# A change to a kernel

A Trainium2 kernel in Tile for eight cores. Each change is traced through the code before it is run; then its result is given, and at the end why.

## The inputs

From the reference program:

~~~python
D_MODEL = 1024
BATCH = 1
SEQ = 256
DEPTH = 2
N_MIXERS = 4
RMS_EPS = 1e-6
HEAD_DIM = 64
N_BUCKETS = 32
MAX_DISTANCE = 1024
N_BIAS_HEADS = D_MODEL // HEAD_DIM
POOL_WINDOWS = (2, 4, 8, 16)
N_POOL_GROUPS = len(POOL_WINDOWS)
POOL_GROUP = D_MODEL // N_POOL_GROUPS
DIL_PAIRS = ((128, 1), (512, 4), (2048, 16))
DIL_HEADS = D_MODEL // HEAD_DIM
DIFF_HEADS = D_MODEL // (2 * HEAD_DIM)
Q_BLOCK = 128
GQA_Q_HEADS = D_MODEL // HEAD_DIM
GQA_KV_HEADS = 4
GQA_WINDOW = 128
D_FF = 7 * D_MODEL // 2
N_EXPERTS = 8
TOP_K = 2
kernel_name = "hybrid_interleaved_encoder"
_drawn_inputs = setup_float32
def setup_float32(seed: int = 0) -> dict:
    key = jax.random.key(0)
    ks = jax.random.split(key, 24)
    f32 = jnp.float32
    def nrm(k, shape, scale):
        return jax.random.normal(k, shape, f32) * scale
    n_a = len(range(0, DEPTH, N_MIXERS))
    n_b = len(range(1, DEPTH, N_MIXERS))
    n_c = len(range(2, DEPTH, N_MIXERS))
    n_d = len(range(3, DEPTH, N_MIXERS))
    n_f = len(range(0, DEPTH, 2))
    n_m = len(range(1, DEPTH, 2))
    D = D_MODEL
    n_dil = len(DIL_PAIRS)
    gqa_cols = (GQA_Q_HEADS + 2 * GQA_KV_HEADS) * HEAD_DIM
    return {
        "x": nrm(ks[0], (BATCH, SEQ, D), 1.0),
        "rel_bias": nrm(ks[1], (N_BUCKETS, N_BIAS_HEADS), 0.5),
        "norm_mix": 1.0 + nrm(ks[2], (DEPTH, D), 0.1),
        "norm_ffn": 1.0 + nrm(ks[3], (DEPTH, D), 0.1),
        "norm_final": 1.0 + nrm(ks[4], (D,), 0.1),
        "a_w_in": nrm(ks[5], (n_a, D, D), D ** -0.5),
        "a_w_group": nrm(ks[6], (n_a, N_POOL_GROUPS, POOL_GROUP, POOL_GROUP), POOL_GROUP ** -0.5),
        "a_scale": 1.0 + nrm(ks[7], (n_a, D), 0.1),
        "a_w_out": nrm(ks[8], (n_a, D, D), D ** -0.5),
        "b_w_in": nrm(ks[9], (n_b, D, n_dil * 3 * DIL_HEADS * HEAD_DIM), D ** -0.5),
        "b_w_out": nrm(ks[10], (n_b, DIL_HEADS * HEAD_DIM, D), (DIL_HEADS * HEAD_DIM) ** -0.5),
        "c_w_in": nrm(ks[11], (n_c, D, 3 * D), D ** -0.5),
        "c_lambda": nrm(ks[12], (n_c, 4, HEAD_DIM), 0.1),
        "c_subln": 1.0 + nrm(ks[13], (n_c, 2 * HEAD_DIM), 0.1),
        "c_w_out": nrm(ks[14], (n_c, D, D), D ** -0.5),
        "d_w_in": nrm(ks[15], (n_d, D, gqa_cols), D ** -0.5),
        "d_sink": nrm(ks[16], (n_d, GQA_Q_HEADS), 1.0),
        "d_w_out": nrm(ks[17], (n_d, GQA_Q_HEADS * HEAD_DIM, D), (GQA_Q_HEADS * HEAD_DIM) ** -0.5),
        "f_w_gate_up": nrm(ks[18], (n_f, D, 2 * D_FF), D ** -0.5),
        "f_w_down": nrm(ks[19], (n_f, D_FF, D), D_FF ** -0.5),
        "m_router": nrm(ks[20], (n_m, D, N_EXPERTS), D ** -0.5),
        "m_w_gate_up": nrm(ks[21], (n_m, N_EXPERTS, D, 2 * D_FF), D ** -0.5),
        "m_w_down": nrm(ks[22], (n_m, N_EXPERTS, D_FF, D), D_FF ** -0.5),
    }
def setup_float32(seed=0):
    import zlib
    import numpy as np
    out = dict(_drawn_inputs(seed))
    spreads = {}
    factors = {}
    for name, (base, spread) in spreads.items():
        noise = np.random.default_rng([zlib.crc32(name.encode()), seed]).standard_normal(out[name].shape)
        drawn = base * np.exp(spread * noise) if base else spread * noise
        out[name] = __import__('jax').numpy.asarray(drawn.astype(out[name].dtype))
    for name, factor in factors.items():
        out[name] = (out[name] * factor).astype(out[name].dtype)
    return out
def setup_inputs():
    return {k: jnp.asarray(v).astype(jnp.bfloat16) for k, v in setup_float32(0).items()}
~~~

## The kernel

This version passes the check below.

~~~python
import math
import numpy as np
import ml_dtypes
import concourse.bass as bass
from concourse import mybir
BF = mybir.dt.bfloat16
F32 = mybir.dt.float32
ALU = mybir.AluOpType
ACT = mybir.ActivationFunctionType
AX = mybir.AxisListType
GROUPS = [list(range(8))]
EPS = 1e-6
NS = 96
NEG = -1e30
def input_shard_spec():
    ax = ("core_a", "core_b", "hbm")
    return {
        "a_w_in": (None, None, ax),
        "a_w_group": (None, ("core_a", "core_b"), "hbm", None),
        "a_scale": (None, ("core_a", "core_b")),
        "a_w_out": (None, ("core_a", "core_b"), None),
        "b_w_out": (None, ax, None),
        "f_w_down": (None, ax, None),
        "m_w_gate_up": (None, ax, None, None),
        "m_w_down": (None, ax, None, None),
        "rel_bias": (None, ax),
    }
def _tok_of_pos():
    pos = np.arange(256)
    a, b, i = pos // 64, (pos // 16) % 4, pos % 16
    return 16 * i + 4 * b + a
def _bucket(rel):
    half, max_exact = 16, 8
    n = np.abs(rel)
    big = max_exact + (
        np.log(np.maximum(n, 1).astype(np.float32) / np.float32(max_exact))
        / np.float32(math.log(1024 / max_exact)) * np.float32(half - max_exact)
    ).astype(np.int32)
    big = np.minimum(big, half - 1)
    return np.where(rel > 0, half, 0) + np.where(n < max_exact, n, big)
def _constants():
    bf = ml_dtypes.bfloat16
    tok = _tok_of_pos()
    c = {}
    pm = np.zeros((8, 128, 2, 256), np.float32)
    for core in range(8):
        w = (2, 4, 8, 16)[core // 2]
        for pos in range(256):
            s = tok[pos]
            lo, hi = max(s - w // 2, 0), min(s + w - w // 2, 256)
            col = np.zeros(256, np.float32)
            col[lo:hi] = 1.0 / (hi - lo)
            col[s] -= 1.0
            pm[core, :, :, pos] = 32 * col.reshape(2, 128).T
    c["pm"] = pm.astype(bf)
    mask = np.zeros((128, 2, 512), np.float32)
    for t in range(2):
        q = np.arange(128) + 128 * t
        k = np.arange(256)
        kt = np.arange(128) + 128 * t
        mask[:, t, 0:256] = np.where(np.abs(tok[k][None] - tok[q][:, None]) <= 64, 0, NEG)
        mask[:, t, 256:384] = np.where(kt[None] // 64 == q[:, None] // 64, 0, NEG)
        mask[:, t, 384:512] = np.where(kt[None] // 16 == q[:, None] // 16, 0, NEG)
    c["mask"] = mask.astype(bf)
    oh = np.zeros((32, 512), np.float32)
    m = np.arange(511)
    oh[_bucket(m - 255), m] = 1.0
    c["oh"] = oh.astype(bf)
    perm = np.zeros((256, 256), np.float32)
    perm[255 - tok, np.arange(256)] = 1.0
    c["perm"] = perm.reshape(2, 128, 256).transpose(1, 0, 2).astype(bf)
    idx = np.arange(128)
    pack = np.zeros((128, 448), np.float32)
    pack[:, 0:128] = np.eye(128)
    pack[:, 128:256] = idx[:, None] < idx[None]
    pack[:, 256:384] = (idx[:, None] % 16 == idx[None] % 16) / 1024.0
    for p in range(128):
        pack[p, 384 + p % 16] = 1.0
        pack[p, 416 + 16 + p % 16] = 1.0
    c["pack"] = pack.astype(bf)
    return c
def kernel(tc, ins, outs):
    nc = tc.nc
    out = outs[0]
    consts = {k: nc.inline_tensor(v, name="k_" + k) for k, v in _constants().items()}
    scratch = nc.dram_tensor("hankel", [2, 512], BF)
    from contextlib import ExitStack
    with ExitStack() as es:
        cpool = es.enter_context(tc.sbuf_pool(name="cpool", bufs=1))
        gu = es.enter_context(tc.sbuf_pool(name="gu", bufs=1))
        xp = es.enter_context(tc.sbuf_pool(name="xp", bufs=1))
        wk = es.enter_context(tc.sbuf_pool(name="wk", bufs=2))
        ps = es.enter_context(tc.psum_pool(name="ps", bufs=5))
        nm = es.enter_context(tc.psum_pool(name="nm", bufs=1))
        recv = [xp.tile([128, 1024], BF, name=f"recv{t}") for t in range(2)]
        hall = [xp.tile([128, 8, 128], BF, name=f"hall{t}") for t in range(2)]
        hN = [xp.tile([128, 8, 128], BF, name=f"hN{t}") for t in range(2)]
        gcol = xp.tile([128, 2], F32, name="gcol")
        shared = [t[:] for t in (*recv, *hall, *hN, gcol)]
        def load(shape, dt, src, name, pool, eng=None):
            t = pool.tile(shape, dt, name=name)
            (eng or nc.sync).dma_start(out=t[:], in_=src)
            return t
        queue, spare = [], [0.0]
        DEP = mybir.DependencyInfo(mybir.DependencyClass.Sync, mybir.DependencyReason.DATA)
        def stream(dst, src, us):
            queue.append((dst, src, us))
        def release(us, after=None):
            us += spare[0]
            while queue and queue[0][2] <= us:
                dst, src, t = queue.pop(0)
                d = nc.sync.dma_start(out=dst, in_=src)
                if after is not None:
                    tc.add_manual_dep(d.ins, after.ins.name, DEP, reason="window")
                    after = None
                us -= t
            spare[0] = min(us, 0.8)
        ET = mybir.EngineType
        with (tc.collective(replica_groups=GROUPS, shared_outs=shared, sems=17) as cc,
              tc.manual_schedule(engines={ET.PE, ET.Activation, ET.DVE, ET.Pool, ET.SP})):
            early1, early2 = ExitStack(), ExitStack()
            ep = early1.enter_context(tc.sbuf_pool(name="ep", bufs=1))
            e2 = early2.enter_context(tc.sbuf_pool(name="e2", bufs=1, side="right"))
            ones = cpool.tile([128, 128], BF, name="ones")
            nc.vector.memset(ones[:], 1.0)
            half = cpool.tile([128, 2], F32, name="half")
            nc.vector.memset(half[:], -0.5)
            tab = cpool.tile([128, 2], F32, name="tab")
            nc.scalar.activation(out=tab[:], in_=half[:], func=ACT.Exp)
            xs = ep.tile([128, 2, 1024], BF, name="xs")
            nc.sync.dma_start(out=xs[:, 0, :], in_=ins["x"][0, 0:128, :])
            nc.sync.dma_start(out=xs[:, 1, :], in_=ins["x"][0, 128:256, :])
            pack = load([128, 448], BF, consts["pack"][:], "pack", cpool)
            idb, lt, sel = pack[:, 0:128], pack[:, 128:256], pack[:, 384:448].rearrange("p (h m) -> p h m", h=2)
            small = ep.tile([10, 128], BF, name="small")
            nc.scalar.dma_start(out=small[0:8, :], in_=ins["norm_mix"][0].rearrange("(k p) -> k p", p=128))
            nc.scalar.dma_start(out=small[8:10, :], in_=ins["a_scale"][0].rearrange("(k p) -> k p", p=128))
            rb = load([32, 2], BF, ins["rel_bias"][:, :], "rb", ep, nc.scalar)
            oh = load([32, 512], BF, consts["oh"][:], "oh", ep, nc.scalar)
            pid = nc.sync.partition_id()
            pm = load([128, 2, 256], BF, consts["pm"][bass.ds(pid, 1)][0], "pm", ep)
            win = load([128, 8, 128], BF, ins["a_w_in"][0].rearrange("(k p) c -> p k c", p=128), "win", ep)
            perm = load([128, 2, 256], BF, consts["perm"][:], "perm", ep)
            wgr = load([128, 256], BF, ins["a_w_group"][0, 0], "wgr", ep)
            wao = ep.tile([128, 2, 1024], BF, name="wao")
            for o in range(2):
                nc.sync.dma_start(out=wao[:, o, :], in_=ins["a_w_out"][0, o * 128:(o + 1) * 128, :])
            xob = ep.tile([128, 2, 128], BF, name="xob")
            xr = ins["x"][0].rearrange("(p b t s) (j f) -> t b s j p f", p=16, b=4, t=2, s=2, j=8)
            core_b = pid % 4
            core_a = pid // 4
            for t in range(2):
                nc.sync.dma_start(out=xob[:, t, :], in_=xr[t][bass.ds(core_b, 1), bass.ds(core_a, 1)][0, 0])
            gn = []
            for i, v in enumerate((ins["norm_ffn"][0], ins["norm_mix"][1], ins["norm_ffn"][1], ins["norm_final"][:])):
                t = cpool.tile([128, 128], BF, name=f"gn{i}")
                nc.sync.dma_start(out=t[:], in_=v.rearrange("(j f) -> j f", j=8).unsqueeze(1).to_broadcast([8, 16, 128]))
                gn.append(t)
            mask = load([128, 2, 512], BF, consts["mask"][:], "mask", ep)
            fgu = ep.tile([128, 8, 2, 448], BF, name="fgu")
            fsrc = ins["f_w_gate_up"][0].rearrange("(k p) f -> p k f", p=128)
            for k in range(0, 8, 2):
                for h in range(2):
                    stream(fgu[:, k:k + 2, h, :], fsrc[:, k:k + 2, bass.ds(pid * 448 + 3584 * h, 448)], 0.695)
            fdn = ep.tile([112, 4, 1024], BF, name="fdn")
            for o in range(4):
                stream(fdn[:, o, :], ins["f_w_down"][0, o * 112:(o + 1) * 112, :], 0.695)
            wrb = ep.tile([128, 8, 8], BF, name="wrb")
            stream(wrb[:], ins["m_router"][0].rearrange("(k p) e -> p k e", p=128), 0.45)
            wqkv = e2.tile([128, 8, 9, 128], BF, name="wqkv")
            bsrc = ins["b_w_in"][0].rearrange("(k p) (s f) -> p k s f", p=128, s=9)
            for g in range(3):
                for k in range(0, 8):
                    stream(wqkv[:, k, 3 * g:3 * g + 3], bsrc[:, k, 3 * g:3 * g + 3, bass.ds(pid * 128, 128)], 0.55)
            wbo = e2.tile([128, 1024], BF, name="wbo")
            stream(wbo[:], ins["b_w_out"][0], 0.78)
            wgu = []
            msrc = ins["m_w_gate_up"][0, 0].rearrange("(k p) f -> p k f", p=128)
            def load_gu(c, pool):
                wgu.append([pool.tile([128, 8, 512], BF, name=f"wgu{c}_{h}", tag=f"wgu{c}_{h}") for h in range(2)])
                for h in range(2):
                    for k in range(0, 8, 2):
                        stream(wgu[c][h][:, k:k + 2, :], msrc[:, k:k + 2, h * 3584 + c * 512: h * 3584 + (c + 1) * 512], 0.794)
            for c in range(5):
                load_gu(c, gu)
            dsrc = ins["m_w_down"][0, 0].rearrange("(f p) d -> p f d", p=128)
            wdn = []
            def load_wdn(pool, tile=None):
                i = len(wdn)
                q, f = i // 14, 2 * (i % 14)
                t = pool.tile([128, 2, 512], BF, name=f"wdn{i}")[:] if tile is None else tile
                stream(t, dsrc[:, f:f + 2, q * 512:(q + 1) * 512], 0.794)
                wdn.append(t)
            release(3.6)
            first = cpool.tile([32, 1], F32, name="first")
            nc.vector.memset(first[:], 0.0)
            nc.vector.memset(first[0:16, :], 1.0)
            second = cpool.tile([32, 1], F32, name="second")
            nc.vector.tensor_scalar(out=second[:], in0=first[:], scalar1=-1.0, scalar2=1.0, op0=ALU.mult, op1=ALU.add)
            iota = cpool.tile([128, 128], BF, name="iota")
            nc.gpsimd.iota(iota[:], pattern=[[1, 128]], base=0, channel_multiplier=0, allow_small_or_imprecise_dtypes=True)
            used = [0]
            last = {}
            def send(dst, src, **kw):
                i = used[0]
                used[0] += 1
                inc = cc.remote_dma_broadcast_einops(dst, src, remote_sem=cc.sems[i], **kw)
                return lambda: cc.wait_inc(cc.sems[i], inc, acquire=[dst])
            def rs_send(t, stage):
                return send(recv[t][:], stage[:], rearrange="R (S p) f -> S (R p) f")
            bank_a = [nm.tile([128, 4, 128], F32, name=f"bank_a{t}") for t in range(2)]
            bank_b = nm.tile([128, 2, 128], F32, name="bank_b")
            warm_ps = bank_b[:, 0]
            def warm(n):
                for _ in range(n):
                    nc.tensor.matmul(warm_ps, lhsT=ones[:], rhs=ones[:], start=True, stop=True)
            def begin_sum(t, prev, ident, name):
                acc = bank_a[t][:, 0]
                nc.tensor.matmul(acc[:], lhsT=ident, rhs=prev, start=True, stop=False)
                return acc
            def add_parts(acc, piece, jjs):
                for i, jj in enumerate(jjs):
                    for h in range(2):
                        nc.tensor.matmul(acc[32 * jj:32 * jj + 32, :], lhsT=sel[:, h, :], rhs=piece(jj, h),
                                         start=False, stop=(h == 1), tile_position=(0, 32 * jj))
            def stats(t, acc, g, name):
                n = f"{name}{t}"
                sq = wk.tile([128, 128], BF, tag="sq", bufs=1, name="sq_" + n)
                ss = wk.tile([128, 1], F32, tag="ss", name="ss_" + n)
                nc.scalar.activation(out=sq[:], in_=acc[:], func=ACT.Square, accum_out=ss[:])
                xg = wk.tile([128, 128], F32, tag="xg", name="xg_" + n)
                nc.vector.tensor_tensor(out=xg[:], in0=acc[:], in1=g[:], op=ALU.mult)
                ms = bank_b[:, 1, t:t + 1]
                nc.tensor.matmul(ms[:], lhsT=blk[:], rhs=ss[:], start=True, stop=True)
                rs = wk.tile([128, 1], F32, tag="rs", name="rs_" + n)
                nc.vector.tensor_scalar(out=rs[:], in0=ms[:], scalar1=EPS, scalar2=None, op0=ALU.add)
                nc.gpsimd.tensor_tensor(out=rs[:], in0=rs[:], in1=half[:, 0:1], op=ALU.pow)
                xn = None
                if name != "d":
                    xn = wk.tile([128, 128], F32, tag=f"xn{t}", name="x_" + n)
                    nc.scalar.copy(out=xn[:], in_=acc[:])
                return rs, xg, xn
            def scaled(t, xg, rs, name):
                hn = wk.tile([128, 128], BF, tag="hn", name=f"hn_{name}{t}")
                nc.vector.tensor_scalar(out=hn[:], in0=xg[:], scalar1=rs[:], scalar2=None, op0=ALU.mult)
                return hn
            def ag_send(t, hn, name):
                tp = bank_a[t][:, 2]
                nc.tensor.matmul(tp[:], lhsT=hn[:], rhs=idb, start=True, stop=True)
                own = wk.tile([128, 128], BF, tag="own", name=f"own_{name}{t}")
                last["own"] = nc.vector.tensor_copy(out=own[:], in_=tp[:])
                return send(hall[t][:], own[:], repeat="R d f -> S d R f")
            def rows(t, hn, dst):
                return send(dst[t][:], hn[:], repeat="R (j p) f -> S (R p) j f", sizes={"j": 8})
            def tall_piece(t):
                return lambda jj, h: recv[t][:, (2 * jj + h) * 128:(2 * jj + h + 1) * 128]
            def hk_of(t, k):
                return hall[t][:, :, k * 16:(k + 1) * 16]
            warm(36)
            ssx = ep.tile([128, 2, 2], F32, name="ssx")
            junk = ep.tile([128, 2, 1024], BF, name="junk")
            for t in range(2):
                nc.scalar.activation(out=junk[:, t, 0:576], in_=xs[:, t, 0:576], func=ACT.Square, accum_out=ssx[:, 0, t:t + 1])
                nc.vector.scalar_tensor_tensor(out=junk[:, t, 576:], in0=xs[:, t, 576:], scalar=1.0, in1=xs[:, t, 576:],
                                               op0=ALU.mult, op1=ALU.mult, accum_out=ssx[:, 1, t:t + 1])
            rsx = ep.tile([128, 2], F32, name="rsx")
            nc.vector.scalar_tensor_tensor(out=rsx[:], in0=ssx[:, 0], scalar=1024 * EPS, in1=ssx[:, 1], op0=ALU.add, op1=ALU.add)
            nc.gpsimd.tensor_tensor(out=rsx[:], in0=rsx[:], in1=half[:], op=ALU.pow)
            sp = ps.tile([128, 10], BF, tag="ps", name="sp")
            nc.tensor.transpose(sp[:], small[:], idb[0:10, 0:10])
            smT = ep.tile([128, 10], F32, name="smT")
            nc.vector.tensor_copy(out=smT[:], in_=sp[:])
            vps = ps.tile([2, 512], F32, tag="ps", name="vps")
            nc.tensor.matmul(vps[:], lhsT=rb[:], rhs=oh[:], start=True, stop=True)
            vsb = ep.tile([2, 512], BF, name="vsb")
            nc.scalar.copy(out=vsb[:], in_=vps[:])
            nc.scalar.dma_start(out=scratch[:, :], in_=vsb[:])
            warm(6)
            blk = cpool.tile([128, 128], F32, name="blk")
            nc.vector.tensor_copy(out=blk[:], in_=pack[:, 256:384])
            idf = cpool.tile([128, 128], F32, name="idf")
            nc.vector.tensor_copy(out=idf[:], in_=idb)
            pms = ep.tile([128, 2, 256], BF, name="pms")
            for t in range(2):
                nc.vector.tensor_scalar(out=pms[:, t, :], in0=pm[:, t, :], scalar1=rsx[:, t:t + 1], scalar2=None, op0=ALU.mult)
            zT = ep.tile([128, 8, 256], BF, name="zT")
            for k in range(8):
                zp = ps.tile([128, 256], F32, tag="ps", name=f"zp{k}")
                for t in range(2):
                    nc.tensor.matmul(zp[:], lhsT=xs[:, t, k * 128:(k + 1) * 128], rhs=pms[:, t, :], start=(t == 0), stop=(t == 1))
                if k % 2 == 0:
                    nc.vector.tensor_scalar(out=zT[:, k, :], in0=zp[:], scalar1=smT[:, k:k + 1], scalar2=None, op0=ALU.mult)
                else:
                    nc.scalar.mul(out=zT[:, k, :], in_=zp[:], mul=smT[:, k:k + 1])
            mixT = ep.tile([128, 256], BF, name="mixT")
            mp = [ps.tile([128, 128], F32, tag="ps", name=f"mp{t}") for t in range(2)]
            for k in range(8):
                for t in range(2):
                    nc.tensor.matmul(mp[t][:], lhsT=win[:, k, :], rhs=zT[:, k, t * 128:(t + 1) * 128], start=(k == 0), stop=(k == 7))
            nc.vector.tensor_copy(out=mixT[:, 0:128], in_=mp[0][:])
            nc.scalar.copy(out=mixT[:, 128:256], in_=mp[1][:])
            yT = ep.tile([128, 2, 256], BF, name="yT")
            for o in range(2):
                yp = ps.tile([128, 256], F32, tag="ps", name=f"yp{o}")
                nc.tensor.matmul(yp[:], lhsT=wgr[:, o * 128:(o + 1) * 128], rhs=mixT[:], start=True, stop=True)
                if o == 0:
                    nc.vector.tensor_scalar(out=yT[:, o, :], in0=yp[:], scalar1=smT[:, 8 + o:9 + o], scalar2=None, op0=ALU.mult)
                else:
                    nc.scalar.mul(out=yT[:, o, :], in_=yp[:], mul=smT[:, 8 + o:9 + o])
            def project(t, name, lhs, rhs, scale=None, between=None):
                stage = wk.tile([128, 1024], BF, tag="stage", name=f"stage{name}{t}")
                for n in range(2):
                    pp = ps.tile([128, 512], F32, tag="ps", name=f"pp{name}{t}{n}")
                    for o, (l, r) in enumerate(zip(lhs, rhs)):
                        nc.tensor.matmul(pp[:], lhsT=l, rhs=r[:, n * 512:(n + 1) * 512], start=(o == 0), stop=(o == len(lhs) - 1))
                    if n == 0 and between:
                        between()
                    if n == 0:
                        if scale is None:
                            nc.vector.tensor_copy(out=stage[:, 0:512], in_=pp[:])
                        else:
                            nc.vector.tensor_scalar(out=stage[:, 0:512], in0=pp[:], scalar1=scale, scalar2=None, op0=ALU.mult)
                    elif scale is None:
                        last["stage"] = nc.scalar.copy(out=stage[:, 512:1024], in_=pp[:])
                    else:
                        last["stage"] = nc.scalar.mul(out=stage[:, 512:1024], in_=pp[:], mul=scale)
                return rs_send(t, stage)
            wait_rs = [project(t, "a", [yT[:, o, t * 128:(t + 1) * 128] for o in range(2)], [wao[:, o, :] for o in range(2)])
                       for t in range(2)]
            hk = ep.tile([128, 2, 2, 256], BF, name="hk")
            for h in range(2):
                for jt in range(2):
                    base = scratch[h:h + 1, jt * 128: jt * 128 + 256]
                    src = bass.AP(tensor=base.tensor, offset=base.offset, ap=[[1, 128], [1, 256]])
                    nc.scalar.dma_start(out=hk[:, jt, h, :], in_=src)
            bias = [[e2.tile([128, 512], BF, name=f"bias{h}{t}") for t in range(2)] for h in range(2)]
            bps = {}
            def bias_mm(h):
                for t in range(2):
                    bp = bps[h, t] = ps.tile([128, 256], F32, tag="ps", name=f"bp{h}{t}")
                    for jt in range(2):
                        hv = hk[:, jt, h, :].rearrange("j (i b a) -> j a b i", i=16, b=4, a=4)
                        nc.tensor.matmul(bp[:], lhsT=perm[:, jt, t * 128:(t + 1) * 128], rhs=hv, start=(jt == 0), stop=(jt == 1))
            def bias_add(h):
                for t in range(2):
                    bp = bps[h, t]
                    nc.vector.tensor_tensor(out=bias[h][t][:, 0:256], in0=bp[:], in1=mask[:, t, 0:256], op=ALU.add)
                    own = bp[:, t * 128:(t + 1) * 128].unsqueeze(1).to_broadcast([128, 2, 128])
                    nc.vector.tensor_tensor(out=bias[h][t][:, 256:512].rearrange("p (g k) -> p g k", g=2), in0=own,
                                            in1=mask[:, t, 256:512].rearrange("p (g k) -> p g k", g=2), op=ALU.add)
            warm(8)
            x1, wait_ag = [None] * 2, [None] * 2
            acc_a = [begin_sum(t, xob[:, t, :], idb, "a") for t in range(2)]
            rs_a, xg_a, hn = [None] * 2, [None] * 2, [None] * 2
            wait_rs[0]()
            add_parts(acc_a[0], tall_piece(0), range(4))
            rs_a[0], xg_a[0], x1[0] = stats(0, acc_a[0], gn[0], "a")
            release(2.4, last["stage"])
            wait_rs[1]()
            add_parts(acc_a[1], tall_piece(1), range(4))
            hn[0] = scaled(0, xg_a[0], rs_a[0], "a")
            rs_a[1], xg_a[1], x1[1] = stats(1, acc_a[1], gn[0], "a")
            wait_ag[0] = ag_send(0, hn[0], "a")
            hn[1] = scaled(1, xg_a[1], rs_a[1], "a")
            bias_mm(0)
            wait_ag[1] = ag_send(1, hn[1], "a")
            release(11.0, last["own"])
            bias_add(0)
            bias_mm(1)
            bias_add(1)
            wr = cpool.tile([128, 8, 8], F32, name="wr")
            hT = [ep.tile([112, 4, 128], BF, name=f"hT{t}") for t in range(2)]
            def gate_up(t, pr):
                bk = ps.tile([112, 2, 2, 128], F32, tag="ps", name=f"fgu{t}{pr}")
                for i in range(2):
                    ft = pr * 2 + i
                    for hh in range(2):
                        for k in range(8):
                            nc.tensor.matmul(bk[:, hh, i, :], lhsT=fgu[:, k, hh, ft * 112:(ft + 1) * 112], rhs=hk_of(t, k),
                                             start=(k == 0), stop=(k == 7))
                th = wk.tile([112, 2, 128], F32, tag="th", bufs=1, name=f"th{t}{pr}")
                nc.scalar.activation(out=th[:], in_=bk[:, 0], func=ACT.Tanh, scale=0.5)
                sg = wk.tile([112, 2, 128], F32, tag="sg", bufs=1, name=f"sg{t}{pr}")
                nc.vector.scalar_tensor_tensor(out=sg[:], in0=th[:], scalar=1.0, in1=bk[:, 0], op0=ALU.add, op1=ALU.mult)
                nc.vector.tensor_tensor(out=hT[t][:, pr * 2:pr * 2 + 2, :], in0=sg[:], in1=bk[:, 1], op=ALU.mult)
            def ffn_down(t, between=None):
                return project(t, "b", [hT[t][:, o, :] for o in range(4)], [fdn[:, o, :] for o in range(4)], scale=0.5,
                               between=between)
            x2 = [None] * 2
            acc_b, hn_b = [None] * 2, [None] * 2
            def sum_b(t):
                acc_b[t] = begin_sum(t, x1[t][:], idf[:], "b")
                wait_rs[t]()
                add_parts(acc_b[t], tall_piece(t), range(4))
                rs, xg, x2[t] = stats(t, acc_b[t], gn[1], "b")
                hn_b[t] = scaled(t, xg, rs, "b")
            def out_b(t):
                wait_ag[t] = ag_send(t, hn_b[t], "b")
                if t == 0:
                    release(1.2, last["own"])
            warm(8)
            wait_ag[0]()
            gate_up(0, 0)
            gate_up(0, 1)
            wait_ag[1]()
            gate_up(1, 0)
            wait_rs[0] = ffn_down(0)
            release(4.0, last["stage"])
            gate_up(1, 1)
            sum_b(0)
            warm(6)
            wait_rs[1] = ffn_down(1, between=lambda: (warm(10), out_b(0)))
            nc.vector.tensor_copy(out=wr[:], in_=wrb[:])
            release(4.0, last["stage"])
            warm(10)
            early1.close()
            m1 = es.enter_context(tc.sbuf_pool(name="m1", bufs=1, reuse_waits="tile"))
            for c in (5, 6):
                load_gu(c, m1)
            for i in range(10):
                load_wdn(m1)
            qk = [e2.tile([128, 3, 2, 128], BF, name=f"qk{t}") for t in range(2)]
            vv = [e2.tile([128, 3, 128], BF, name=f"vv{t}") for t in range(2)]
            hsb = [None] * 2
            at = {}
            def qkv_begin(t):
                wait_ag[t]()
                hsb[t] = e2.tile([128, 8, 128], BF, name=f"hs{t}", tag="hs", bufs=1)
                nc.gpsimd.tensor_copy(out=hsb[t][:].rearrange("d k (r p) -> d k r p", r=8),
                                      in_=hall[t][:].rearrange("d r (k p) -> d k r p", k=8))
            def qk_group(t, g):
                for s in range(2):
                    qp = ps.tile([128, 128], F32, tag="ps", name=f"qp{t}{g}{s}")
                    for k in range(8):
                        nc.tensor.matmul(qp[:], lhsT=wqkv[:, k, g * 3 + s, :], rhs=hk_of(t, k), start=(k == 0), stop=(k == 7))
                    if s == 0:
                        nc.scalar.mul(out=qk[t][:, g, 0, :], in_=qp[:], mul=0.125)
                    else:
                        nc.vector.tensor_copy(out=qk[t][:, g, 1, :], in_=qp[:])
            def v_all(t, k0=0, k1=8):
                if k0 == 0:
                    at["v", t] = ps.tile([128, 3, 128], F32, tag="ps", name=f"vp{t}")
                vp = at["v", t]
                for k in range(k0, k1):
                    nc.tensor.matmul(vp[:], lhsT=hsb[t][:, k, :], rhs=wqkv[:, k, 2::3, :], start=(k == 0), stop=(k == 7))
                if k1 == 8:
                    nc.scalar.copy(out=vv[t][:], in_=vp[:])
            qkv_begin(0)
            qk_group(0, 0)
            sum_b(1)
            assert len(queue) <= 75, len(queue)
            qk_group(0, 1)
            out_b(1)
            release(15.0, last["own"])
            qk_group(0, 2)
            v_all(0)
            qkv_begin(1)
            for g in range(3):
                qk_group(1, g)
            def logits(t, h):
                hs = slice(h * 64, h * 64 + 64)
                S = ps.tile([128, 512], F32, tag="ps", name=f"S{t}{h}")
                nc.tensor.matmul(S[:], lhsT=idb, rhs=bias[h][t][:], start=True, stop=False)
                q = qk[t][hs, :, 0, :]
                nc.tensor.matmul(S[:, 0:128], lhsT=q[:, 0], rhs=qk[0][hs, 0, 1, :], start=False, stop=False)
                nc.tensor.matmul(S[:, 128:256], lhsT=q[:, 0], rhs=qk[1][hs, 0, 1, :], start=False, stop=False)
                nc.tensor.matmul(S[:, 256:384], lhsT=q[:, 1], rhs=qk[t][hs, 1, 1, :], start=False, stop=False)
                nc.tensor.matmul(S[:, 384:512], lhsT=q[:, 2], rhs=qk[t][hs, 2, 1, :], start=False, stop=True)
                nmx = wk.tile([128, 1], F32, tag="nmx", name=f"nmx{t}{h}")
                nc.vector.tensor_reduce(out=nmx[:], in_=S[:], axis=AX.X, op=ALU.max, negate=True)
                P = e2.tile([128, 512], BF, tag="P", bufs=4, name=f"P{t}{h}")
                Z = wk.tile([128, 1], F32, tag="Z", bufs=4, name=f"Z{t}{h}")
                nc.scalar.activation(out=P[:], in_=S[:], func=ACT.Exp, bias=nmx[:], scale=1.0, accum_out=Z[:])
                at[t, h] = [P, Z]
            def flip(t, h):
                P, Z = at[t, h]
                rz = wk.tile([128, 1], F32, tag="rz", name=f"rz{t}{h}")
                nc.vector.reciprocal(rz[:], Z[:])
                dg = e2.tile([128, 128], BF, tag="dg", bufs=4, name=f"dg{t}{h}")
                nc.vector.tensor_scalar(out=dg[:], in0=idb, scalar1=rz[:], scalar2=None, op0=ALU.mult)
                at[t, h] = [P, dg]
            def flip_mm(t, h):
                P, dg = at[t, h]
                PTp = ps.tile([128, 4, 128], F32, tag="ps", name=f"PTp{t}{h}")
                for b in range(4):
                    nc.tensor.matmul(PTp[:, b, :], lhsT=P[:, b * 128:(b + 1) * 128], rhs=dg[:], start=True, stop=True)
                at[t, h] = PTp
            def flip_copy(t, h):
                PTp = at[t, h]
                PT = e2.tile([128, 4, 128], BF, tag="PT", bufs=2, name=f"PT{t}{h}")
                if h == 1:
                    nc.vector.tensor_copy(out=PT[:], in_=PTp[:])
                else:
                    nc.scalar.copy(out=PT[:], in_=PTp[:])
                at[t, h] = PT
            def values(t, h, op):
                hs = slice(h * 64, h * 64 + 64)
                PT = at[t, h]
                for b, (kt, g) in enumerate(((0, 0), (1, 0), (t, 1), (t, 2))):
                    nc.tensor.matmul(op[hs, :], lhsT=vv[kt][:, g, hs], rhs=PT[:, b, :], start=(b == 0), stop=(b == 3),
                                     tile_position=(0, h * 64))
            def attn_out(t, op):
                oT = e2.tile([128, 128], BF, tag="oT", bufs=2, name=f"oT{t}")
                nc.vector.tensor_copy(out=oT[:], in_=op[:])
                wait_rs[t] = project(t, "c", [oT[:]], [wbo])
            op = [bank_a[t][:, 1] for t in range(2)]
            logits(0, 0)
            logits(0, 1)
            v_all(1, 0, 4)
            logits(1, 0)
            flip(0, 0)
            logits(1, 1)
            flip(0, 1)
            v_all(1, 4, 8)
            flip_mm(0, 0)
            flip_copy(0, 0)
            flip_mm(0, 1)
            flip(1, 0)
            flip_copy(0, 1)
            values(0, 0, op[0])
            flip_mm(1, 0)
            flip_copy(1, 0)
            flip(1, 1)
            values(0, 1, op[0])
            flip_mm(1, 1)
            attn_out(0, op[0])
            release(1.6, last["stage"])
            flip_copy(1, 1)
            values(1, 0, op[1])
            values(1, 1, op[1])
            attn_out(1, op[1])
            release(2.4, last["stage"])
            x3, wait_h = [None] * 2, [None] * 2
            rsc = wk.tile([32, 1], F32, tag="rsc", name="rsc", bufs=1)
            acc_c = [begin_sum(t, x2[t][:], idf[:], "c") for t in range(2)]
            rs_c, xg_c = [None] * 2, [None] * 2
            rtp = [None] * 2
            hfT = wk.tile([128, 8, 2, 16], F32, tag="hfT", name="hfT", bufs=1)
            def rotate(t):
                rtp[t] = ps.tile([128, 128], F32, tag="ps", name=f"rtp{t}")
                nc.tensor.transpose(rtp[t][:], xg_c[t][:], idf[:])
            def rotate_copy(t):
                nc.scalar.copy(out=hfT[:, :, t, :], in_=rtp[t][:].rearrange("d (j p) -> d j p", j=8))
            warm(10)
            wait_rs[0]()
            add_parts(acc_c[0], tall_piece(0), range(4))
            rs_c[0], xg_c[0], x3[0] = stats(0, acc_c[0], gn[2], "c")
            rotate(0)
            rotate_copy(0)
            wait_rs[1]()
            add_parts(acc_c[1], tall_piece(1), range(4))
            hn3 = scaled(0, xg_c[0], rs_c[0], "c")
            wait_h[0] = rows(0, hn3, hN)
            rs_c[1], xg_c[1], x3[1] = stats(1, acc_c[1], gn[2], "c")
            rotate(1)
            rotate_copy(1)
            hn3 = scaled(1, xg_c[1], rs_c[1], "c")
            wait_h[1] = rows(1, hn3, hN)
            last["hn"] = nc.vector.tensor_copy(out=rsc[:], in_=rs_c[0][0:32, :])
            nc.vector.tensor_tensor(out=rsc[:], in0=rsc[:], in1=first[:], op=ALU.mult)
            nc.vector.scalar_tensor_tensor(out=rsc[:], in0=second[:], scalar=rs_c[1][0:32, :], in1=rsc[:], op0=ALU.mult, op1=ALU.add)
            release(2.4, last["hn"])
            early2.close()
            lp = es.enter_context(tc.sbuf_pool(name="lp", bufs=1, side="right", reuse_waits="tile"))
            for i in range(18):
                load_wdn(lp)
            lg = ps.tile([32, 8], F32, tag="ps", name="lg")
            for k in range(8):
                nc.tensor.matmul(lg[:], lhsT=hfT[:, k].rearrange("d t p -> d (t p)"), rhs=wr[:, k, :], start=(k == 0), stop=(k == 7))
            mx = wk.tile([32, 8], F32, tag="mx", name="mx")
            nc.vector.max(out=mx[:], in_=lg[:])
            nm0 = wk.tile([32, 1], F32, tag="nm0", name="nm0")
            nc.vector.tensor_scalar(out=nm0[:], in0=mx[:, 0:1], scalar1=rsc[:], scalar2=-1.0, op0=ALU.mult, op1=ALU.mult)
            E = wk.tile([32, 8], F32, tag="E", name="E")
            nc.scalar.activation(out=E[:], in_=lg[:], func=ACT.Exp, bias=nm0[:], scale=rsc[:])
            gt = wk.tile([32, 8], F32, tag="gt", name="gt")
            den = wk.tile([32, 1], F32, tag="den", name="den")
            nc.vector.scalar_tensor_tensor(out=gt[:], in0=lg[:], scalar=mx[:, 1:2], in1=E[:], op0=ALU.is_ge, op1=ALU.mult,
                                           accum_out=den[:])
            rden = wk.tile([32, 1], F32, tag="rden", name="rden")
            nc.vector.reciprocal(rden[:], den[:])
            last["gt"] = nc.vector.tensor_scalar(out=gt[:], in0=gt[:], scalar1=rden[:], scalar2=None, op0=ALU.mult)
            wait_g = send(gcol[:], gt[:], rearrange="R (t p) S -> S (R p) t", sizes={"t": 2})
            release(1e9, last["gt"])
            wait_h[0]()
            wait_h[1]()
            wait_g()
            mk = lp.tile([128, 2], BF, name="mk")
            nc.vector.tensor_scalar(out=mk[:], in0=gcol[:], scalar1=0.0, scalar2=None, op0=ALU.is_gt)
            mkf = lp.tile([128, 2], F32, name="mkf")
            nc.vector.tensor_scalar(out=mkf[:], in0=gcol[:], scalar1=0.0, scalar2=None, op0=ALU.is_gt)
            rk = ps.tile([128, 3], F32, tag="ps", name="rk")
            nc.tensor.matmul(rk[:, 0:1], lhsT=lt, rhs=mk[:, 0:1], start=True, stop=True)
            nc.tensor.matmul(rk[:, 1:2], lhsT=lt, rhs=mk[:, 1:2], start=True, stop=False)
            nc.tensor.matmul(rk[:, 1:2], lhsT=ones[:], rhs=mk[:, 0:1], start=False, stop=True)
            for t in range(2):
                nc.tensor.matmul(rk[:, 2:3], lhsT=ones[:], rhs=mk[:, t:t + 1], start=(t == 0), stop=(t == 1))
            rks = lp.tile([128, 3], F32, name="rks")
            nc.vector.tensor_copy(out=rks[:], in_=rk[:])
            hid = lp.tile([128, 28, NS], BF, name="hid")
            oh_b = lp.tile([128, 2, NS], BF, name="ohb")
            hg = lp.tile([128, 8, NS], BF, name="hg")
            def pick(base, name):
                rank = rks
                if base:
                    rank = wk.tile([128, 3], F32, tag="rank", name="rank" + name, bufs=1)
                    nc.vector.tensor_scalar(out=rank[:], in0=rks[:], scalar1=-float(base), scalar2=None, op0=ALU.add)
                for t in range(2):
                    nc.vector.tensor_scalar(out=oh_b[:, t], in0=iota[:, 0:NS], scalar1=rank[:, t:t + 1], scalar2=mkf[:, t:t + 1],
                                            op0=ALU.is_equal, op1=ALU.mult)
                for q in range(2):
                    gp = ps.tile([128, 4, NS], F32, tag="ps", name=f"hgp{name}{q}")
                    for i in range(4):
                        for t in range(2):
                            nc.tensor.matmul(gp[:, i, :], lhsT=hN[t][:, q * 4 + i, :], rhs=oh_b[:, t, :], start=(t == 0), stop=(t == 1))
                    if q == 0:
                        nc.vector.tensor_copy(out=hg[:, 0:4], in_=gp[:])
                    else:
                        nc.scalar.copy(out=hg[:, 4:8], in_=gp[:])
            def slot_f32(name):
                oh_f = wk.tile([128, 2, NS], F32, tag="ohf", name="ohf" + name, bufs=1)
                nc.vector.tensor_copy(out=oh_f[:], in_=oh_b[:])
                return oh_f
            def slot_tables(name, ohT, gsl, oh_f):
                gs = ps.tile([NS, 1], F32, tag="ps", name="gs" + name)
                for t in range(2):
                    nc.tensor.matmul(gs[:], lhsT=oh_f[:, t, :], rhs=gcol[:, t:t + 1], start=(t == 0), stop=(t == 1))
                nc.vector.tensor_scalar(out=gsl[:], in0=gs[:], scalar1=0.5, scalar2=None, op0=ALU.mult)
                otp = ps.tile([NS, 2, 128], BF, tag="ps", name="otp" + name)
                for t in range(2):
                    nc.tensor.transpose(otp[:, t, :], oh_b[:, t, :], idb)
                nc.vector.tensor_copy(out=ohT[:], in_=otp[:])
            def expert_up(c, name, dst):
                bk = []
                for h in range(2):
                    b = ps.tile([128, 4, NS], F32, tag="ps", name=f"m{name}{c}{h}")
                    for i in range(4):
                        for k in range(8):
                            nc.tensor.matmul(b[:, i, :], lhsT=wgu[c][h][:, k, i * 128:(i + 1) * 128], rhs=hg[:, k, :],
                                             start=(k == 0), stop=(k == 7))
                    bk.append(b)
                th = wk.tile([128, 4, NS], F32, tag="th", name=f"mth{name}{c}", bufs=1)
                nc.scalar.activation(out=th[:], in_=bk[0][:], func=ACT.Tanh, scale=0.5)
                sg = wk.tile([128, 4, NS], F32, tag="sg", name=f"msg{name}{c}", bufs=1)
                nc.vector.scalar_tensor_tensor(out=sg[:], in0=th[:], scalar=1.0, in1=bk[0][:], op0=ALU.add, op1=ALU.mult)
                nc.vector.tensor_tensor(out=dst, in0=sg[:], in1=bk[1][:], op=ALU.mult)
            gsl = lp.tile([NS, 1], F32, name="gsl")
            ohT = lp.tile([NS, 2, 128], BF, name="ohT")
            extra = [hall[t][:].rearrange("p j f -> p (j f)") for t in range(2)]
            pick(0, "")
            ohf0 = slot_f32("")
            cnt = lp.tile([1, 1], mybir.dt.int32, name="cnt")
            nc.vector.tensor_copy(out=cnt[:], in_=rks[0:1, 2:3])
            for c in range(7):
                expert_up(c, "", hid[:, c * 4:c * 4 + 4, :])
                if c == 0:
                    slot_tables("", ohT, gsl, ohf0)
                    for t in range(2):
                        nc.gpsimd.memset(extra[t], 0.0)
                    count = nc.values_load(cnt[0:1, 0:1], min_val=0, max_val=256,
                                           engines=[ET.PE, ET.Activation, ET.DVE])
            with tc.If(count > NS):
                for n in range(1, -(-256 // NS)):
                    pick(n * NS, f"x{n}")
                    gslx = lp.tile([NS, 1], F32, name=f"gslx{n}", tag="gslx")
                    ohTx = lp.tile([NS, 2, 128], BF, name=f"ohTx{n}", tag="ohTx")
                    slot_tables(f"x{n}", ohTx, gslx, slot_f32(f"x{n}"))
                    ypx = [bank_a[q][:].rearrange("p a b -> p (a b)") for q in range(2)]
                    for c in range(7):
                        hx = wk.tile([128, 4, NS], BF, tag="hx", name=f"hx{n}{c}", bufs=1)
                        expert_up(c, f"x{n}", hx[:])
                        for i in range(4):
                            f = c * 4 + i
                            for q in range(2):
                                nc.tensor.matmul(ypx[q][0:NS, :], lhsT=hx[:, i, :], rhs=wdn[q * 14 + f // 2][:, f % 2, :],
                                                 start=(f == 0), stop=(f == 27))
                    for q in range(2):
                        y = lp.tile([NS, 512], BF, name=f"yx{n}{q}", tag="y", bufs=1)
                        nc.vector.tensor_scalar(out=y[:], in0=ypx[q][0:NS, :], scalar1=gslx[:], scalar2=None, op0=ALU.mult)
                        for t in range(2):
                            pp = ps.tile([128, 512], F32, tag="ps", name=f"px{n}{q}{t}")
                            nc.tensor.matmul(pp[:], lhsT=ohTx[:, t, :], rhs=y[:], start=True, stop=True)
                            dst = extra[t][:, q * 512:(q + 1) * 512]
                            nc.vector.tensor_tensor(out=dst, in0=pp[:], in1=dst, op=ALU.add)
            def down(q, f0, f1, yp):
                for f in range(f0, f1):
                    for i in range(2):
                        nc.tensor.matmul(yp[i][:], lhsT=hid[:, f, :], rhs=wdn[q * 14 + f // 2][:, f % 2, i * 256:(i + 1) * 256],
                                         start=(f == 0), stop=(f == 27))
            def scatter(q, yp):
                y = lp.tile([NS, 512], BF, name=f"y{q}", tag="y", bufs=1)
                nc.vector.tensor_scalar(out=y[:, 0:256], in0=yp[0][:], scalar1=gsl[:], scalar2=None, op0=ALU.mult)
                nc.scalar.mul(out=y[:, 256:512], in_=yp[1][:], mul=gsl[:])
                stage = wk.tile([128, 2, 512], BF, tag="stage", name=f"stageD{q}")
                for t in range(2):
                    pp = ps.tile([128, 512], F32, tag="ps", name=f"pd{q}{t}")
                    nc.tensor.matmul(pp[:], lhsT=idb, rhs=extra[t][:, q * 512:(q + 1) * 512], start=True, stop=False)
                    nc.tensor.matmul(pp[:], lhsT=ohT[:, t, :], rhs=y[:], start=False, stop=True)
                    if t == 0:
                        nc.vector.tensor_copy(out=stage[:, t], in_=pp[:])
                    else:
                        nc.scalar.copy(out=stage[:, t], in_=pp[:])
                return send(recv[q][:].rearrange("p (t f) -> p t f", t=2), stage[:], rearrange="R (S p) t f -> S (R p) t f")
            yp = [[ps.tile([NS, 256], F32, tag="ps", name=f"yp0{i}") for i in range(2)]]
            down(0, 0, 28, yp[0])
            yp.append([ps.tile([NS, 256], F32, tag="ps", name=f"yp1{i}") for i in range(2)])
            down(1, 0, 4, yp[1])
            w0 = scatter(0, yp[0])
            down(1, 4, 28, yp[1])
            accs = [begin_sum(t, x3[t][:], idf[:], "d") for t in range(2)]
            w1 = scatter(1, yp[1])
            def half_piece(q, t):
                return lambda jj, h: recv[q][:, t * 512 + (2 * (jj - 2 * q) + h) * 128: t * 512 + (2 * (jj - 2 * q) + h + 1) * 128]
            w0()
            for t in range(2):
                add_parts(accs[t], half_piece(0, t), (0, 1))
            w1()
            wf = [None] * 2
            for t in range(2):
                add_parts(accs[t], half_piece(1, t), (2, 3))
                rs, xg, _ = stats(t, accs[t], gn[3], "d")
                yo = scaled(t, xg, rs, "d")
                wf[t] = rows(t, yo, hall)
            orr = out[0].rearrange("(p b t s) f -> t s b p f", p=16, b=4, t=2, s=2)
            for t in range(2):
                wf[t]()
                for s in range(2):
                    (nc.sync if s == 0 else nc.scalar).dma_start(out=orr[t, s], in_=hall[t][s * 64:(s + 1) * 64].rearrange("p j f -> p (j f)"))
~~~

## The check

Each version is built for the chip and then run in the instruction-level simulator with its race detector on. The run must end, and the outputs must be finite and agree with the reference within bounds. A version can fail by a data race, a semaphore race, a deadlock, NaN or inf, wrong values, a read of memory that it has not written, or a refusal by the build. The simulator fills memory that was never written with NaN and refuses most reads of bytes that still belong to an earlier tile. Tile gives a tile its slot at its first write; tiles of one tag take their slots in the order in which the code first writes them, while other ready work may be reordered; a deadlock over slots is found when the kernel is built.

## Change 1, to the kernel above

~~~diff
--- before.py
+++ after.py
@@ -10,7 +10,7 @@
 AX = mybir.AxisListType
 GROUPS = [list(range(8))]
 EPS = 1e-6
-NS = 96
+NS = 88
 NEG = -1e30
 def input_shard_spec():
     ax = ("core_a", "core_b", "hbm")
@@ -123,6 +123,8 @@
             e2 = early2.enter_context(tc.sbuf_pool(name="e2", bufs=1, side="right"))
             ones = cpool.tile([128, 128], BF, name="ones")
             nc.vector.memset(ones[:], 1.0)
+            zero = cpool.tile([128, 128], BF, name="zero")
+            nc.vector.memset(zero[:], 0.0)
             half = cpool.tile([128, 2], F32, name="half")
             nc.vector.memset(half[:], -0.5)
             tab = cpool.tile([128, 2], F32, name="tab")
@@ -659,6 +661,49 @@
                         nc.gpsimd.memset(extra[t], 0.0)
                     count = nc.values_load(cnt[0:1, 0:1], min_val=0, max_val=256,
                                            engines=[ET.PE, ET.Activation, ET.DVE])
+            def down_begin(q):
+                yp = [ps.tile([128, 2, NS], F32, tag="ps", name=f"yp{q}{i}") for i in range(2)]
+                for i in range(2):
+                    nc.tensor.matmul(yp[i][:].rearrange("d b n -> d (b n)"), lhsT=zero[:], rhs=hid[:, 0:2, :].rearrange("p b n -> p (b n)"),
+                                     start=True, stop=False)
+                return yp
+            def down(q, f0, f1, yp):
+                for f in range(f0, f1):
+                    for b in range(4):
+                        nc.tensor.matmul(yp[b // 2][:, b % 2, :], lhsT=wdn[q * 14 + f // 2][:, f % 2, b * 128:(b + 1) * 128],
+                                         rhs=hid[:, f, :], start=False, stop=(f == 27 and b % 2 == 1))
+            def turn(q, yp):
+                yt = lp.tile([128, 4, NS], BF, name=f"yt{q}", tag="yt", bufs=1)
+                nc.vector.tensor_copy(out=yt[:, 0:2], in_=yp[0][:])
+                nc.scalar.copy(out=yt[:, 2:4], in_=yp[1][:])
+                yn = [ps.tile([NS, 2, 128], F32, tag="ps", name=f"yn{q}{i}") for i in range(2)]
+                return yt, yn
+            def turn_mm(q, yt, yn):
+                for b in range(4):
+                    nc.tensor.matmul(yn[b // 2][:, b % 2, :], lhsT=yt[:, b, :], rhs=idb, start=True, stop=True)
+                y = lp.tile([NS, 512], BF, name=f"y{q}", tag="y", bufs=1)
+                nc.vector.tensor_scalar(out=y[:, 0:256], in0=yn[0][:].rearrange("n b d -> n (b d)"), scalar1=gsl[:], scalar2=None, op0=ALU.mult)
+                nc.scalar.mul(out=y[:, 256:512], in_=yn[1][:].rearrange("n b d -> n (b d)"), mul=gsl[:])
+                return y
+            def scatter(q, y):
+                stage = wk.tile([128, 2, 512], BF, tag="stage", name=f"stageD{q}")
+                pps = []
+                for t in range(2):
+                    if q == 0:
+                        pp = bank_a[t][:].rearrange("p a b -> p (a b)")
+                    else:
+                        pp = ps.tile([128, 512], F32, tag="ps", name=f"pd{q}{t}")[:]
+                    nc.tensor.matmul(pp, lhsT=idb, rhs=extra[t][:, q * 512:(q + 1) * 512], start=True, stop=False)
+                    pps.append(pp)
+                for t in range(2):
+                    nc.tensor.matmul(pps[t], lhsT=ohT[:, t, :], rhs=y[:], start=False, stop=True)
+                    if t == 0:
+                        nc.vector.tensor_copy(out=stage[:, t], in_=pps[t])
+                    else:
+                        nc.scalar.copy(out=stage[:, t], in_=pps[t])
+                return send(recv[q][:].rearrange("p (t f) -> p t f", t=2), stage[:], rearrange="R (S p) t f -> S (R p) t f")
+            yp0 = down_begin(0)
+            down(0, 0, 28, yp0)
             with tc.If(count > NS):
                 for n in range(1, -(-256 // NS)):
                     pick(n * NS, f"x{n}")
@@ -682,33 +727,16 @@
                             nc.tensor.matmul(pp[:], lhsT=ohTx[:, t, :], rhs=y[:], start=True, stop=True)
                             dst = extra[t][:, q * 512:(q + 1) * 512]
                             nc.vector.tensor_tensor(out=dst, in0=pp[:], in1=dst, op=ALU.add)
-            def down(q, f0, f1, yp):
-                for f in range(f0, f1):
-                    for i in range(2):
-                        nc.tensor.matmul(yp[i][:], lhsT=hid[:, f, :], rhs=wdn[q * 14 + f // 2][:, f % 2, i * 256:(i + 1) * 256],
-                                         start=(f == 0), stop=(f == 27))
-            def scatter(q, yp):
-                y = lp.tile([NS, 512], BF, name=f"y{q}", tag="y", bufs=1)
-                nc.vector.tensor_scalar(out=y[:, 0:256], in0=yp[0][:], scalar1=gsl[:], scalar2=None, op0=ALU.mult)
-                nc.scalar.mul(out=y[:, 256:512], in_=yp[1][:], mul=gsl[:])
-                stage = wk.tile([128, 2, 512], BF, tag="stage", name=f"stageD{q}")
-                for t in range(2):
-                    pp = ps.tile([128, 512], F32, tag="ps", name=f"pd{q}{t}")
-                    nc.tensor.matmul(pp[:], lhsT=idb, rhs=extra[t][:, q * 512:(q + 1) * 512], start=True, stop=False)
-                    nc.tensor.matmul(pp[:], lhsT=ohT[:, t, :], rhs=y[:], start=False, stop=True)
-                    if t == 0:
-                        nc.vector.tensor_copy(out=stage[:, t], in_=pp[:])
-                    else:
-                        nc.scalar.copy(out=stage[:, t], in_=pp[:])
-                return send(recv[q][:].rearrange("p (t f) -> p t f", t=2), stage[:], rearrange="R (S p) t f -> S (R p) t f")
-            yp = [[ps.tile([NS, 256], F32, tag="ps", name=f"yp0{i}") for i in range(2)]]
-            down(0, 0, 28, yp[0])
-            yp.append([ps.tile([NS, 256], F32, tag="ps", name=f"yp1{i}") for i in range(2)])
-            down(1, 0, 4, yp[1])
-            w0 = scatter(0, yp[0])
-            down(1, 4, 28, yp[1])
+            yp1 = down_begin(1)
+            t0 = turn(0, yp0)
+            down(1, 0, 4, yp1)
+            y0 = turn_mm(0, *t0)
+            down(1, 4, 10, yp1)
+            w0 = scatter(0, y0)
+            down(1, 10, 28, yp1)
+            t1 = turn(1, yp1)
             accs = [begin_sum(t, x3[t][:], idf[:], "d") for t in range(2)]
-            w1 = scatter(1, yp[1])
+            w1 = scatter(1, turn_mm(1, *t1))
             def half_piece(q, t):
                 return lambda jj, h: recv[q][:, t * 512 + (2 * (jj - 2 * q) + h) * 128: t * 512 + (2 * (jj - 2 * q) + h + 1) * 128]
             w0()
~~~

### Trace

1. Hunks in order.
 - `NS = 88`: resizes `hid`, `oh_b`, `hg`, `ohT`, `gsl`, the `ohf`/`th`/`sg`/`hx` tags, the If threshold and the rank bases.
 - `zero` in `cpool`: [128,128] BF, a DVE memset.
 - New helpers before the If: `down_begin`, `down`, `turn`, `turn_mm`, `scatter`. They touch tag "ps" (5 banks), `bank_a`, the new `lp` tag "yt", "y" and "stage".
 - `yp0 = down_begin(0)` and `down(0, 0, 28, yp0)` now come before the If.
 - The old helpers go. The tail becomes turn / `turn_mm` / scatter, interleaved with `down(1, ...)`.

2. NS. Does every token still have a slot? Slots 0..87 are served by the main path. `range(1, -(-256 // 88))` is n = 1, 2, so the bases are 88 and 176, covering up to 263. A core with 89..96 tokens now enters the If, whose branch works on any remainder: `rank = rks - base`, compared with `iota[:, 0:NS]`. Ranks 88 and up match nothing in the main pass, so no token is counted twice. Bank sizes: `[128, 4, 88]` F32 is 1408 B, below 2048.

3. Partition counts of 88. `otp` is [88,2,128], `gs` [88,1], `ohT` [88,2,128]; each reader uses the same NS. As the Trainium skill states for PSUM, a write with M=88 sets bits over three quadrants, so partitions 88..95 carry set bits with stale data. Nothing reads those rows through an NS tile, and each later group in the bank begins with `start=True`, which clears them. Closed.

4. Space. `cpool` +256 B. `lp`: yt 4*88*2 = +704, hid -448, oh_b -32, hg -128, so +96. `wk`: th -128 (1536 to 1408, still above the FFN's 1024), sg -128, ohf -64, hx -64, so -384. Net -32 B per partition.

5. `down_begin`: `lhsT=zero[:]` is 128x128 and `rhs=hid[:, 0:2, :]` is 128x176, giving [128,176] in a tile of [128,2,88]. `zero` is memset at the start. hid[:, 0:2] is written by `expert_up(0, ...)` and is finite, so the product is 0 with its bits set on all 176 columns.

6. `down`: does the missing per-column start hurt? f=0, b=0: `wdn[0][:, 0, 0:128]` against `hid[:, 0, :]` goes to yp[0][:,0,:] with start=False. The bit is set, so it adds to 0. b=1 adds in columns 88..175 without clearing the first half. Middle trip f=13, q=1: wdn[14+6][:,1]. Last f=27, q=1: wdn[14+13]=wdn[27]; the list has 10+18=28 entries. `stop=True` comes only on b=1 and b=3. The Trainium skill says last_mm has no observable effect, so the first half's bits and data are complete regardless.

7. Orientation. out = lhsT.T @ rhs = (d, slot). `turn_mm` gives yt[:, b, :].T @ idb = (slot, d) at [88,128]; b=0,1 fill yn[0], b=2,3 fill yn[1]. Flattened, yn[0] is d 0..255 and yn[1] d 256..511, matching `y[:, 0:256]` and `y[:, 256:512]`. The start=True on b=1 clears bits in the bank that holds b=0, but b=0 is a finished single product; only bits go, not data. The gate scale `gsl` (0.5 folded in) is still applied once. One extra bf16 rounding at yt is small.

8. PSUM slots while yp0 is held across the If. Inside the branch two of five banks are occupied, leaving three. The most alive at once is `expert_up`'s pair bk[0], bk[1]; `gp`, `gs`, `otp` and `pp` are read soon after by DVE or ACT. Could a branch tile be forced onto yp0's bank? Slots are taken from a free pool, and two or three free banks suffice. `ypx` lies in `bank_a`, which yp0 does not use. No cycle arises.

9. PSUM slots in the tail. down_begin(1) takes two, so yp0+yp1 = 4. `turn(0)` writes its DVE and ACT copies of yp0 before any yn write; yn tiles get a slot only at first write in `turn_mm`. yn[0] takes the fifth bank; yn[1] needs a yp0 bank, released by a copy that depends only on `down(0)`. PE waits for yt there anyway. For q=1: yp1 is copied out, yn0 was consumed by y0, and yn1 takes two. scatter(1) then needs two for pd10 and pd11, both opened before y1 is read; at most yn1(2)+pd(2)=4. No deadlock.

10. Tags with bufs=1. yt1's first write waits for turn_mm(0)'s matmuls, earlier on PE. y1 waits for scatter(0)'s two `lhsT=ohT` matmuls, also earlier on PE. "stage" keeps its two slots, one per D send.

11. `bank_a` in scatter(0). Is anything live in it? Its previous users are sums and the If's `ypx`, read before the If ends. `pp` covers the whole bank, opened by the `extra` matmul with start=True, then added to by y. `begin_sum(t, x3[t][:], ...)` writes `bank_a[t][:, 0]` with start=True after scatter(0) in code order, so Tile orders it behind the stage copies that read the bank. Opened earlier, those sums would have been destroyed; `accs` comes after `w0 = scatter(0, y0)`. scatter(1) uses "ps" banks, so the open sums survive until add_parts.

12. `extra` and remote writes. `extra[t]` is memset on Pool at c==0, possibly added to in the If, and read in scatter after it. Remote rows into `hall` start only after `w1()`, which needs every core's D1 stage, and that stage depends on both t matmuls reading `extra`. The number of sends is unchanged, so `sems=17` still fits, and recv[q] is sent in the same order.

13. If crossing. `down(0)` needs wdn 0..13, all queued by `release(1e9, ...)` before. The branch overwrites `hg` and `oh_b` but neither `hid`, `gsl` nor `ohT`, so `down(1, ...)` afterwards reads good hid. Operands are legal: DVE and ACT read one PSUM tensor each, and GpSimd touches none of it.

14. Weighing. No fault was found. The riskiest new access is the full-bank use of `bank_a` in scatter(0), closed by `accs = [begin_sum(...)]` standing after it. Next comes yp0 held across the If, where three free banks meet a need of two. What remains is builder handling of a PSUM tile alive across a conditional. The forecast is a pass.

Verdict before the run: it passes the check (chance of passing: 86 in 100).

### Result

The version deadlocked.

~~~text
concourse.bass_interp.DeadlockException: Deadlock detected!
Tile hgpx10_1927 (needed by I-1922, BassTileConditionalBlock from kernel.py::707) is waiting for a slot of tag 'ps' of pool 'ps' (bufs=5); only 2 of that tag's slots are held (by yp00_1806, yp01_1807), but this control-flow block can't start until as many are free as its body uses.
If the tiles on a line above must be live at the same time, raise bufs= for their tag or give some of them another tag.
Core 0, ins I-3149, InstMatmult from kernel.py::667 deadlocked waiting for instruction I-1922, BassTileConditionalBlock from kernel.py::707 to start in instruction I-3149
Core 0, ins I-3149, InstMatmult from kernel.py::667 deadlocked waiting for instruction I-3145, InstMatmult from kernel.py::727 to start in instruction I-3149
Core 0, ins I-3150, InstMatmult from kernel.py::667 deadlocked waiting for instruction I-3149, InstMatmult from kernel.py::667 to start in instruction I-3150
Core 0, ins I-3152, InstTensorCopy from kernel.py::677 deadlocked waiting for instruction I-1922, BassTileConditionalBlock from kernel.py::707 to start in instruction I-3152
Core 0, ins I-3153, InstTensorCopy from kernel.py::678 deadlocked waiting for instruction I-1922, BassTileConditionalBlock from kernel.py::707 to start in instruction I-3153
Core 0, ins I-3156, InstMatmult from kernel.py::673 deadlocked waiting for instruction I-3149, InstMatmult from kernel.py::667 to start in instruction I-3156
Core 0, ins I-3156, InstMatmult from kernel.py::673 deadlocked waiting for instruction I-3150, InstMatmult from kernel.py::667 to start in instruction I-3156
Core 0, ins I-3156, InstMatmult from kernel.py::673 deadlocked waiting for instruction I-3145, InstMatmult from kernel.py::727 to start in instruction I-3156
Core 0, ins I-3157, InstMatmult from kernel.py::673 deadlocked waiting for instruct
~~~

## Trying a fix

The message says that the conditional block I-1922 waits for slots of tag `ps` (bufs=5), first named by `hgpx10`, while `yp00` and `yp01` hold two. The printed rule is that the block starts only when as many slots are free as its body uses. The body writes `hgp`, `gs`, `otp`, two `m` tiles per `expert_up`, and `px`; more than three slots is therefore what the block must want, likely all five. `yp0 = down_begin(0)` before the If takes two, and `turn(0, yp0)` releases them only after it, so neither can proceed. Step 8 counted tiles alive at once instead. The message is cut after that. This repair keeps `yp0` outside `ps`. `bank_a` serves `ypx`; `bank_b` is idle between `stats` c and d, and 4*88*4 = 1408 B fit its bank. `yp1` opens after the If.

~~~diff
--- before.py
+++ after.py
@@ -212,5 +212,5 @@
                 return send(recv[t][:], stage[:], rearrange="R (S p) f -> S (R p) f")
             bank_a = [nm.tile([128, 4, 128], F32, name=f"bank_a{t}") for t in range(2)]
-            bank_b = nm.tile([128, 2, 128], F32, name="bank_b")
+            bank_b = nm.tile([128, 4, 128], F32, name="bank_b")
             warm_ps = bank_b[:, 0]
             def warm(n):
@@ -663,4 +663,7 @@
                                            engines=[ET.PE, ET.Activation, ET.DVE])
             def down_begin(q):
+                if q == 0:
+                    nc.tensor.matmul(bank_b[:, :, 0:NS], lhsT=zero[:], rhs=hid[:, 0:4, :], start=True, stop=False)
+                    return [bank_b[:, 2 * i:2 * i + 2, 0:NS] for i in range(2)]
                 yp = [ps.tile([128, 2, NS], F32, tag="ps", name=f"yp{q}{i}") for i in range(2)]
                 for i in range(2):
@@ -672,5 +675,5 @@
                     for b in range(4):
                         nc.tensor.matmul(yp[b // 2][:, b % 2, :], lhsT=wdn[q * 14 + f // 2][:, f % 2, b * 128:(b + 1) * 128],
-                                         rhs=hid[:, f, :], start=False, stop=(f == 27 and b % 2 == 1))
+                                         rhs=hid[:, f, :], start=False, stop=(f == 27 and (b == 3 or (q == 1 and b == 1))))
             def turn(q, yp):
                 yt = lp.tile([128, 4, NS], BF, name=f"yt{q}", tag="yt", bufs=1)
~~~

No `ps` tile now lives across the If, so all five slots can fall free before it. `bank_b` grows to 2048 B, still one bank, and eight banks remain in total. One start over all four blocks sets their bits, and `hid[:, 0:4]` is what `expert_up(0, ...)` wrote. `stats` d touches `bank_b` only after `turn(0)` copied it. The tail needs four `ps` slots at most. The risk left is the strided output or a fault hidden behind the deadlock. Chance of passing: 86 in 100.

The patched version passed the check.

The run confirms that, with `yp00` and `yp01` off tag `ps`, the build orders the block and the outputs agree; it was not run on a chip. The patch cures the fault and keeps `down(0, 0, 28, yp0)` before the If. It gives up separate banks for the two copies in `turn(0, yp0)`, which Tile now orders. How many slots the body wants stays unprinted, and the `stop` hunk was not tested alone.

## Why change 1 failed

The rule that decides the case stands in the message: a control-flow block starts only when as many slots of a tag are free as its body uses. What the body needs at one moment does not count. Before the change no `ps` accumulator was held across `with tc.If(count > NS):`, since `down(0, 0, 28, yp[0])` came after it.

On a chip. The build stops while the instructions are being ordered, so no program exists and nothing reaches a chip.

The trace in hindsight. Step 8 went wrong. It asked the right question, counted the right two held banks, and closed on "two or three free banks suffice": the free number is exactly three. It sized the need by the tiles alive at one moment inside the body. That was assumed for straight-line code and carried into a conditional.

The printed code gave grounds to distrust it: `yp0` is written before the If, its sole readers sit after it, and the body's tiles share its five-slot tag. "No cycle arises" was asserted without asking what must happen before the block may start.

Step 9 says that the copy of `yp0` "depends only on `down(0)`", though the block stands ahead of the copies. Step 11's list of the earlier users of `bank_a` leaves out `tp` in `ag_send` and the attention's `op`; both are read long before `scatter(0, y0)`, so its conclusion is not affected. Step 13 considered only SBUF operands crossing the If. Step 14 named the PSUM tile alive across the conditional as what remained, yet ranked it below `bank_a` and repeated the error of step 8 in "a need of two". The patched version still holds an accumulator across the If, in `bank_b`, so the tag was what mattered.

To carry over. When a change leaves tiles of a pool tag held where a `tc.If` is to start, compare the free slots of that tag with the slots that the whole body uses of it, not with the body's peak of live tiles.
